# A change to a kernel

A Trainium2 kernel in Tile. Each change is traced through the code before it is run; then its result is given, and at the end why.

## The inputs

From the reference program:

~~~python
D_MODEL = 1024
BATCH = 1
SEQ = 1024
DEPTH = 2
SB_HEADS = 8
SB_HEAD_DIM = 64
SB_WIDTH = SB_HEADS * SB_HEAD_DIM
RET_HEADS = 4
RET_HEAD_DIM = 128
RET_WIDTH = RET_HEADS * RET_HEAD_DIM
EVEN_IN = 3 * SB_WIDTH + 4 * RET_WIDTH
GLA_HEADS = 4
GLA_DK = 128
GLA_DV = 256
GLA_K_WIDTH = GLA_HEADS * GLA_DK
GLA_V_WIDTH = GLA_HEADS * GLA_DV
GLA_GATE_RANK = 16
GLA_GATE_TAU = 16.0
ODD_IN = 2 * GLA_K_WIDTH + 2 * GLA_V_WIDTH + GLA_GATE_RANK
D_FF = 2816
CONV_WIDTH = 3
Q_BLOCK = 128
RET_CHUNK = 128
GLA_CHUNK = 64
ROPE_BASE = 10000.0
EPS = 1e-6
N_EVEN = (DEPTH + 1) // 2
N_ODD = DEPTH // 2
kernel_name = "hybrid_stickbreak_retention_gla_convffn"
_drawn_inputs = setup_inputs
def setup_inputs(seed: int = 0) -> dict:
    key = jax.random.key(seed)
    ks = jax.random.split(key, 20)
    f32 = jnp.float32
    def nrm(k, shape, scale):
        return jax.random.normal(k, shape, f32) * scale
    return {
        'x': nrm(ks[0], (BATCH, SEQ, D_MODEL), 1.0),
        'mix_norm_g': 1.0 + nrm(ks[1], (DEPTH, D_MODEL), 0.02),
        'even_w_in': nrm(ks[2], (N_EVEN, D_MODEL, EVEN_IN), D_MODEL ** -0.5),
        'sb_q_gain': 1.0 + nrm(ks[3], (N_EVEN, SB_HEAD_DIM), 0.02),
        'sb_k_gain': 1.0 + nrm(ks[4], (N_EVEN, SB_HEAD_DIM), 0.02),
        'ret_out_gain': 1.0 + nrm(ks[5], (N_EVEN, RET_HEAD_DIM), 0.02),
        'even_w_out': nrm(ks[6], (N_EVEN, SB_WIDTH + RET_WIDTH, D_MODEL), (SB_WIDTH + RET_WIDTH) ** -0.5),
        'odd_w_in': nrm(ks[7], (N_ODD, D_MODEL, ODD_IN), D_MODEL ** -0.5),
        'gla_w_alpha': nrm(ks[8], (N_ODD, GLA_GATE_RANK, GLA_K_WIDTH), GLA_GATE_RANK ** -0.5),
        'gla_b_alpha': nrm(ks[9], (N_ODD, GLA_K_WIDTH), 0.1),
        'gla_out_gain': 1.0 + nrm(ks[10], (N_ODD, GLA_DV), 0.02),
        'odd_w_out': nrm(ks[11], (N_ODD, GLA_V_WIDTH, D_MODEL), GLA_V_WIDTH ** -0.5),
        'ffn_norm_g': 1.0 + nrm(ks[12], (DEPTH, D_MODEL), 0.02),
        'ffn_w_up': nrm(ks[13], (DEPTH, D_MODEL, 2 * D_FF), D_MODEL ** -0.5),
        'ffn_conv_w': nrm(ks[14], (DEPTH, CONV_WIDTH, D_FF), CONV_WIDTH ** -0.5),
        'ffn_conv_b': nrm(ks[15], (DEPTH, D_FF), 0.01),
        'ffn_w_down': nrm(ks[16], (DEPTH, D_FF, D_MODEL), D_FF ** -0.5),
    }
def setup_inputs(seed=0):
    import zlib
    import numpy as np
    out = dict(_drawn_inputs(seed))
    spreads = {}
    factors = {'sb_q_gain': 8.0,
     'sb_k_gain': 8.0,
     'ret_out_gain': 4.598,
     'gla_b_alpha': 2.909,
     'gla_out_gain': 6.198,
     'ffn_norm_g': 2.784,
     'ffn_conv_b': 7.837}
    for name, (base, spread) in spreads.items():
        noise = np.random.default_rng([zlib.crc32(name.encode()), seed]).standard_normal(out[name].shape)
        drawn = base * np.exp(spread * noise) if base else spread * noise
        out[name] = __import__('jax').numpy.asarray(drawn.astype(out[name].dtype))
    for name, factor in factors.items():
        out[name] = (out[name] * factor).astype(out[name].dtype)
    return out
~~~

## The kernel

This version passes the check below. Parts that the changes do not touch are left out, as marked.

~~~python
import contextlib
import functools
import itertools
import numpy as np
import concourse.bass as bass
import concourse.tile as tile
from concourse import mybir
F32 = mybir.dt.float32
F32R = mybir.dt.float32r
BF16 = mybir.dt.bfloat16
AF = mybir.ActivationFunctionType
ALU = mybir.AluOpType
PSUM = bass.MemoryType.PSUM
P = 128
T = 1024
D = 1024
NC = 8
NF = 22
EPS = 1e-6
HALVES = (slice(0, 512), slice(512, 1024))
class Trunk:
    def __init__(self, nc, tc, a, out):
        self.nc, self.tc, self.a, self.out = nc, tc, a, out
    ORDER = (1, 2, 6, 7, 5, 4, 3)
    def op(self, p):
        return [self.big[p >= 12].tile([P, 512], F32R, tag=f"s{p}{t}", name="op", bufs=1) for t in "hl"]
    def pj(self, name, tag="pj"):
        return self.psum.tile([P, 512], F32, tag=tag, name=name, bufs=2)
    def stat(self, name, tag="st"):
        return self.psum.tile([P, 512], F32, tag=tag, name=name, bufs=1)
    def silu(self, out, x, back):
        nc, tc = self.nc, self.tc
        with tc.high_priority():
            i = nc.scalar.activation(out, x, AF.Silu)
            if back:
                with tc.issue_after(i.ins):
                    nc.scalar.preload_act_table_set("natural_log_exp_and_others")
    def load_weight(self, src, cols=D):
        parts = []
        for o in range(0, cols, 512):
            n = min(512, cols - o)
            raw = self.wp.tile([P, 512], F32, tag="wr", name="wr", bufs=6)[:, :n]
            self.nc.sync.dma_start(raw, src[:, o:o + n])
            parts.append(raw)
        return parts
    def operand(self, x, engine=None):
        nc = self.nc
        n = x.shape[1]
        hi = self.wp.tile([P, 512], F32R, tag="wh", name="wh", bufs=6)[:, :n]
        self.last_hi = nc.scalar.copy(hi, x).ins
        lo = self.wp.tile([P, 512], F32R, tag="wl", name="wl", bufs=6)[:, :n]
        self.last_lo = (engine or nc.gpsimd).tensor_tensor(lo, x, hi.bitcast(F32), op=ALU.subtract).ins
        return hi, lo
    def split_weight(self, src, cols=D):
        return [self.operand(raw) for raw in self.load_weight(src, cols)]
    def unit(self, ps, ops, half, c, m=P, last=NC - 1):
        nc = self.nc
        s = HALVES[half]
        per = NC // len(ops)
        hi, lo = ops[c // per]
        w = slice((c % per) * m, (c % per + 1) * m)
# ... lines 62 to 75 stand in the diff
        for hs in halves:
            for c in range(NC):
# ... lines 78 to 91 stand in the diff
                tb = 2 * tp + k
                o = ps[:, k * 256:(k + 1) * 256]
                t = slice(tb * P, (tb + 1) * P)
                for c in range(NC):
                    hi, lo = ws[c // 2]
                    w = slice((c % 2) * 256, (c % 2 + 1) * 256)
# ... lines 98 to 103 stand in the diff
                                     scale=self.rstd_tok[:, tb:tb + 1])
            yield
    def mean(self, name, x, hi, lo):
        nc = self.nc
        nc.scalar.copy(hi, x)
        nc.vector.tensor_tensor(lo, x, hi.bitcast(F32), op=ALU.subtract)
        ps = self.stat(name)
        nc.tensor.matmul(ps, self.ones_r, hi, start=True, stop=False)
        nc.tensor.matmul(ps, self.ones_r, lo, start=False, stop=True)
        return ps
    def rsqrt(self, out, mean, tmp, k=1.0):
        nc = self.nc
        nc.scalar.activation(out, mean, AF.Ln, scale=k, bias=self.eps)
        nc.scalar.activation(out, out, AF.Exp, scale=-0.5)
        nc.vector.scalar_tensor_tensor(tmp, mean, EPS / k, out, op0=ALU.add, op1=ALU.mult)
        nc.vector.scalar_tensor_tensor(tmp, tmp, -0.5 * k, out, op0=ALU.mult, op1=ALU.mult)
        nc.vector.scalar_tensor_tensor(out, tmp, 1.5, out, op0=ALU.add, op1=ALU.mult)
    def rms(self, pool, mean, n, eps, tag):
        nc = self.nc
        r = pool.tile([P, n], F32, tag=tag, name="rms", bufs=2)
        if isinstance(eps, float):
            nc.vector.tensor_scalar(r, mean, eps, None, op0=ALU.add)
        else:
            nc.vector.tensor_tensor(r, mean, eps.broadcast_to([P, n]), op=ALU.add)
        nc.gpsimd.tensor_tensor(r, r, self.mhalf.broadcast_to([P, n]), op=ALU.pow)
        return r
    def spread(self, ps, r):
        for j in range(r.shape[1]):
            self.nc.tensor.transpose(ps[:, j * P:(j + 1) * P], r[:, j:j + 1].broadcast_to([P, P]), self.ident)
    def norm_begin(self, pool, bufs=1, tags=("ssum0", "ssum1", "nsq")):
# ... lines 134 to 137 left out
    def square_sum(self, h, on_pool=False, add_on_pool=False, halves=(0, 1)):
        nc = self.nc
        add = (nc.gpsimd if add_on_pool else nc.vector).tensor_tensor
        for i in halves:
            s, ssum = HALVES[i], self.ssum[i]
# ... lines 143 to 146 left out
            if self.ntmp is None:
# ... lines 148 to 155 left out
            add(ssum, ssum, sq, op=ALU.add)
    def norm_chunk(self, c, h, gi, **kw):
# ... lines 158 to 160 left out
        g = self.gains[:, gi * NC + c:gi * NC + c + 1]
        hi = self.xs.tile([P, T], F32R, tag="xs", name="xhi", bufs=16)
        nc.scalar.activation(hi, h, AF.Copy, scale=g)
        lo = self.xs.tile([P, T], F32R, tag="xs", name="xlo", bufs=16)
        nc.vector.scalar_tensor_tensor(lo, h, g, hi.bitcast(F32), op0=ALU.mult, op1=ALU.subtract)
        self.xhi.append(hi)
        self.xlo.append(lo)
        self.square_sum(h, **kw)
    def norm_half(self, c, h, gi, half):
        nc = self.nc
        s = HALVES[half]
        if c not in self.xhi:
            self.xhi[c], self.xlo[c] = [self.xs.tile([P, T], F32R, tag="xs", name="x", bufs=16) for _ in range(2)]
        g = self.gains[:, gi * NC + c:gi * NC + c + 1]
        nc.scalar.activation(self.xhi[c][:, s], h[:, s], AF.Copy, scale=g)
        nc.vector.scalar_tensor_tensor(self.xlo[c][:, s], h[:, s], g, self.xhi[c][:, s].bitcast(F32),
                                       op0=ALU.mult, op1=ALU.subtract)
        self.square_sum(h, add_on_pool=True, halves=(half,))
    def norm_end(self):
        nc = self.nc
        ps = self.stat("pt")
        for tb in range(NC):
            nc.tensor.matmul(ps[:, tb:tb + 1], self.ssum[tb // 4][:, tb % 4 * P:(tb % 4 + 1) * P],
                             self.ones_d[:, 0:1], start=True, stop=True)
        self.rstd_tok = self.rms(self.cp, ps[:, :NC], NC, EPS, "rstdt")
        self.rstd = self.cp.tile([P, T], F32, tag="rstd", name="rstd", bufs=1)
        for i, (s, tag) in enumerate(zip(HALVES, ("O", "st"))):
            ps = self.stat("pn", tag)
            self.spread(ps, self.rstd_tok[:, 4 * i:4 * i + 4])
            nc.scalar.copy(self.rstd[:, s], ps)
    def out_left(self, wsrc, d, get, engine, early):
# ... lines 192 to 199 left out
        def add(o, a, b, op=ALU.subtract):
            nc.gpsimd.tensor_tensor(raw[o], raw[a], raw[b], op=op)
        def sums():
# ... lines 203 to 205 left out
            add("21", "11", "21")
            add("s2", "22", "21")
        load("11")
        if early:
            sums()
            yield
        yield operand("11")
        load("12")
        if early:
            add("11", "s2", "11", ALU.add)
            yield
        yield operand("12")
        if not early:
            sums()
        yield operand("s2")
        yield operand("21")
        if not early:
            add("11", "s2", "11", ALU.add)
        yield operand("11")
        yield operand("22")
        add("12", "12", "s2")
        yield operand("12")
    def out_lefts(self, wsrc, ds, n, engine=None, early=False):
        def get(i):
            def f(k):
                if i == 0 and k != "s2" and engine is None and not early:
                    return self.wp.tile([P, 512], F32, tag="wr", name="wr", bufs=6)
# ... lines 233 to 235 left out
        ops = [self.out_left(wsrc, d, get(i), engine, early) for i, d in enumerate(ds)]
        made = [[], []]
        for _ in range(n):
            for i in range(2):
                made[i].append(next(ops[i]))
        return [itertools.chain(m, o) for m, o in zip(made, ops)]
    def out_sum(self, cat, k, c, engine):
        i, j = c, c + 4
        t1, t2 = HALVES
# ... lines 245 to 250 left out
    def out_hi(self, cat, k, c):
        i, j = c, c + 4
        b = cat[i if k in (1, 5, 7) else j][:, HALVES[k in (3, 5, 6)]]
        if k not in self.right[c]:
            self.right[c][k] = self.op(self.slot[c, k])
        return self.nc.scalar.copy(self.right[c][k][0], b).ins
    def out_lo(self, cat, k, c, engine):
        i, j = c, c + 4
        b = cat[i if k in (1, 5, 7) else j][:, HALVES[k in (3, 5, 6)]]
# ... lines 260 to 270 left out
    def out_first(self, cat, res, norm, mm, gate):
# ... lines 272 to 274 left out
        self.right = [{} for _ in range(4)]
        self.slot = {(c, k): o + c for k, o in ((7, 0), (5, 4), (4, 8), (1, 12), (2, 16), (3, 20), (6, 24))
                     for c in range(4)}
# ... lines 278 to 287 left out
        with tc.manual_schedule(engines=self.MANUAL):
            for c in range(4):
                sm(5, c, g)
            next(norm)
            for _ in mm:
                pass
            for c in range(4):
                H(1, c)
            next(norm)
            for c in range(4):
                L(1, c, g if c == 3 else v)
            for _ in norm:
                pass
# ... lines 301 to 303 left out
            next(group)
# ... lines 305 to 323 left out
    def out_group(self, ds, ops, h, res, part, cs=range(4)):
        nc = self.nc
        t1, t2 = HALVES
        banks = {}
        begin = {}
        def product(bank, k):
            lefts = [next(o) for o in ops]
            start = (bank, 0) not in banks
            if start:
                for p in range(2):
                    banks[bank, p] = self.pj("out", {"x": "z", "y": "T", "z": "pj"}[bank])
            order = [(p, c) for c in cs for p in range(2)] if part and k == 1 else \
                [(p, c) for p in range(2) for c in cs]
            for p, c in order:
                ps = banks[bank, p]
                (hi, lo), (bh, bl) = lefts[p], self.right[c][k]
                w = slice(c * P, (c + 1) * P)
# ... lines 341 to 343 left out
        def sums(block, bank, end):
            for p, d in enumerate(ds):
                d, s = d + (4 if block[0] == "2" else 0), HALVES[block[1] == "2"]
                if (block, p) not in begin:
                    begin[block, p] = h[d][:, s] if not part else \
                        self.rr.tile([P, 512], F32, tag="rr", name="rr", bufs=8)
                    nc.sync.dma_start(begin[block, p], res[d][:, s])
                x = begin[block, p]
                i = nc.vector.tensor_tensor(h[d][:, s] if end else x, banks[bank, p], x, op=ALU.add)
                self.last_sum = i.ins
        product("x", 1)
        yield
        sums("11", "x", False)
        yield
# ... lines 358 to 362 left out
        yield
# ... lines 364 to 367 left out
        yield
        product("x", 5)
        sums("22", "x", True)
        product("z", 4)
        sums("21", "z", True)
        product("x", 3)
        sums("12", "x", True)
    def sb_qk(self, gain, pool, key):
        nc = self.nc
        ts = [self.lp.tile([P, T], F32R, tag="L", name="qk", bufs=10) for _ in range(2 + key)]
        rows = slice(0, 64), slice(64, 128)
        def evac(half, ps):
            s = HALVES[half]
# ... lines 381 to 392 stand in the diff
            for hd in range(2):
                own, other = rows[hd], rows[1 - hd]
                t = ts[hd][own, s]
                nc.scalar.copy(t, e[0][own])
                low = ts[2][own, s] if key else ts[hd][other, s]
                nc.gpsimd.tensor_tensor(low, e[0][own], t.bitcast(F32), op=ALU.subtract)
                if key:
                    nc.scalar.copy(ts[hd][other, s], t)
# ... lines 401 to 457 stand in the diff
        def evac(half, ps):
            s = HALVES[half]
            t = pool.tile([P, 512], F32, tag="e0", name="e0", bufs=2)
            u = pool.tile([P, 512], F32, tag="e1", name="e1", bufs=2)
            nc.vector.tensor_tensor(t, ps, self.cos[:, s], op=ALU.mult)
# ... lines 463 to 470 stand in the diff
        dcol = self.cols[:, 20 + h:21 + h]
        gch = float((1.0 - 2.0 ** (-5 - h)) ** 128)
        kz = self.lp.tile([P, T], F32, tag="L", name="kz", bufs=10)
        for s in HALVES:
            tp = self.psum.tile([P, 512], F32, tag="T", name="kzT", bufs=2)
            for j in range(4):
                o = s.start + j * P
                nc.tensor.transpose(tp[:, j * P:(j + 1) * P], k[:, o:o + P], self.ident)
            nc.scalar.activation(kz[:, s], tp, AF.Copy, scale=zeta)
        state = None
        for half, s in enumerate(HALVES):
            sc = self.psum.tile([P, 512], F32, tag="T", name="sc", bufs=2)
            for j in range(4):
# ... lines 484 to 486 left out
            nc.vector.scalar_tensor_tensor(
                st.rearrange("p (a b) -> p a b", b=P), sc.rearrange("p (a b) -> p a b", b=P), dcol,
                self.causal.unsqueeze(1).broadcast_to([P, 4, P]), op0=ALU.mult, op1=ALU.mult)
            ob = self.psum.tile([P, 512], F32, tag="O", name="ro", bufs=1)
            for j in range(4):
                n = half * 4 + j
                js = slice(j * P, (j + 1) * P)
                ns = slice(n * P, (n + 1) * P)
                vn = v[:, n, vc:vc + P]
                nc.tensor.matmul(ob[:, js], vn, st[:, js], start=True, stop=(n == 0))
                if n > 0:
                    nc.tensor.matmul(ob[:, js], state, q[:, ns], start=False, stop=True)
                if n < NC - 1:
                    cb = self.psum.tile([P, 512], F32, tag="z", name="cb", bufs=2)[:, :P]
# ... lines 501 to 504 left out
                    else:
                        nc.vector.scalar_tensor_tensor(new, state, gch, cb, op0=ALU.mult, op1=ALU.add)
                    state = new
            if h == 3 and half == 1:
                sq, o = [com.tile([P, 512], F32, tag="e1", name="e1", bufs=2) for _ in range(2)]
            else:
                sq, o = [pool.tile([P, 512], F32, tag=t, name=t, bufs=1) for t in ("e3", "e5")]
            nc.scalar.activation(sq, ob, AF.Square)
            nc.scalar.activation(o, ob, AF.Copy, scale=self.cols[:, 2:3])
            def norm(s=s, sq=sq, o=o):
# ... lines 515 to 517 left out
                yield
                r = self.rms(pool, ps[:, :4], 4, self.epsxi[:, h:h + 1], "r4")
                yield
# ... lines 521 to 527 left out
            if half == 0:
                for _ in norm():
                    pass
        return norm()
    def gate(self, src, cat, res, pool, norm):
        nc = self.nc
        ps = [self.pj("pj") for _ in range(2)]
        ops = self.split_weight(src)
        self.lefts = self.out_lefts(self.a["wo_e"], (0, 1), 2)
        def mms():
            for c in (0, *range(NC - 1, 0, -1)):
                for half in range(2):
                    self.unit(ps[half], ops, half, c, last=1)
                yield
        mm = mms()
        for _ in range(3):
            next(mm)
        u = [None, None]
        def evac(half, step):
            s = HALVES[half]
            if step == 0:
                t = pool.tile([P, 512], F32, tag="e0", name="e0", bufs=2)
                nc.vector.tensor_tensor(t, ps[half], self.rstd[:, s], op=ALU.mult)
                u[half] = t
                i = nc.scalar.activation(t, t, AF.Silu)
                if half == 1:
                    with self.tc.issue_after(i.ins):
                        nc.scalar.preload_act_table_set("natural_log_exp_and_others")
                return i.ins
            else:
                return nc.vector.tensor_tensor(cat[7][:, s], cat[7][:, s], u[half], op=ALU.mult).ins
        return self.out_first(cat, res, norm, mm, evac)
    def mixer_constants(self, pool, even=True):
# ... lines 561 to 564 left out
        self.ones8 = pool.tile([P, 1], F32, name="ones8")
        self.zeros = pool.tile([P, 1], F32, name="zeros")
        self.ident_bf = pool.tile([P, P], BF16, name="ident_bf")
        self.mneg = pool.tile([P, P], BF16, name="mneg")
        neg = self.wp.tile([P, 512], F32, tag="wr", name="neg", bufs=6)[:, :P]
        nc.sync.dma_start(neg, a["con"][:, 2 * P:])
        nc.vector.tensor_copy(self.ident_bf, self.ident)
        nc.vector.tensor_copy(self.mneg, neg)
        nc.vector.memset(self.bd, 0.0)
        nc.vector.memset(self.bd[0:64, 0:1], 1.0 / 64)
        nc.vector.memset(self.bd[64:128, 1:2], 1.0 / 64)
        nc.vector.memset(self.ones8, 1.0 / 128)
        nc.vector.memset(self.zeros, 0.0)
# ... lines 578 to 614 stand in the diff
                nc.sync.dma_start(self.sin, a["rope"][1])
# ... lines 616 to 646 stand in the diff
        return cat, group
    def gla_block(self, d, half, h):
        c, g = d % 4, self.gains[:, 2 * NC + d:2 * NC + d + 1]
        s = HALVES[half]
        if (d >= 4, half) != (False, 1):
            k = {(False, 0): 1, (True, 0): 2, (True, 1): 3}[d >= 4, half]
            self.direct(c, k, h[:, s], g)
        if (d >= 4, half) == (False, 1):
            self.late.append((h, half))
        else:
            self.square_sum(h, add_on_pool=(d >= 4) != (half == 1), halves=(half,))
    def direct(self, c, k, x, g):
        nc = self.nc
        hi, lo = self.right[c][k] = self.op(self.slot[c, k])
        nc.scalar.activation(hi, x, AF.Copy, scale=g)
        nc.vector.scalar_tensor_tensor(lo, x, g, hi.bitcast(F32), op0=ALU.mult, op1=ALU.subtract)
    def gla_split(self, k, c, x, engine):
        nc = self.nc
        hi, lo = self.right[c][k] = self.op(self.slot[c, k])
        i = nc.scalar.copy(hi, x)
        engine.tensor_tensor(lo, x, hi.bitcast(F32), op=ALU.subtract)
        return i.ins
    def gla_mixed(self, cs, h, keep=()):
        nc = self.nc
        t1, t2 = HALVES
        t = {}
        for i, c in enumerate(cs):
            ga, gb = [self.gains[:, 2 * NC + d:2 * NC + d + 1] for d in (c, c + 4)]
# ... lines 675 to 680 left out
        yield
# ... lines 682 to 688 left out
        for c in cs:
            z, w = t[c][2], h[c + 4][:, t1]
            gb = self.gains[:, 2 * NC + c + 4:2 * NC + c + 5]
            nc.vector.scalar_tensor_tensor(w, w, gb, z, op0=ALU.mult, op1=ALU.subtract)
            self.gla_split(4, c, w, nc.vector)
    def pair_raw(self, u, v):
        raw = {}
        for k, src, s in (("11", u, 0), ("21", v, 0), ("22", v, 1), ("12", u, 1)):
            raw[k] = self.load_weight(src[:, s * 512:(s + 1) * 512], 512)[0]
        return raw
    def project_pair(self, u, v, fin, pool, s2, ahead=False):
        nc = self.nc
        ops = self.up_operands(self.pair_raw(u, v), s2)
        if ahead:
            ops = iter(list(ops))
        banks = {}
        def product(bank, k):
            hi, lo = next(ops)
            start = bank not in banks
            if start:
                banks[bank] = self.psum.tile([P, 512], F32, tag="T" if bank == "z" else "pj", name="pp", bufs=2)
            ps = banks[bank]
            for c in range(4):
                bh, bl = self.right[c][k]
                w = slice(c * P, (c + 1) * P)
# ... lines 714 to 717 left out
        def add(x, y):
            nc.vector.tensor_tensor(y, x, y, op=ALU.add)
            return y
        p, p2, p7 = [pool.tile([P, 512], F32, tag=t, name=t, bufs=1) for t in ("p", "p2", "p7")]
        nc.scalar.copy(p, product("x", 1))
        yield
        fin("11", add(product("y", 2), p))
        yield
        nc.scalar.copy(p2, product("x", 6))
        yield
        nc.scalar.copy(p7, product("z", 7))
        yield
        fin("22", add(product("x", 5), p7))
        yield
        fin("21", add(product("z", 4), p2))
        yield
        fin("12", product("x", 3))
        yield
    def value_operands(self, hp, s):
        a = self.a
        cs = slice(s * 512, (s + 1) * 512)
        u, v = a["wod_v"][2 * hp], a["wod_v"][2 * hp + 1]
        raw = {}
        for k, src in (("11", u[0]), ("21", v[0]), ("22", v[1]), ("12", u[1])):
            raw[k] = self.load_weight(src[:, cs], 512)[0]
        return self.up_operands(raw, self.wp.tile([P, 512], F32, tag="wr", name="ws", bufs=6))
    def gla_values(self, s, ops, vt):
        nc = self.nc
        banks = {}
        def product(bank, k):
            hi, lo = next(ops)
            start = bank not in banks
            if start:
                tag = {"x": "pj", "y": "z", "z": "T"}[bank]
                banks[bank] = [self.psum.tile([P, 512], F32, tag=tag, name="pv", bufs=2) for _ in range(2)]
            for i in range(4):
                ps = banks[bank][i // 2][:, (i % 2) * 256:(i % 2 + 1) * 256]
                t = slice(i * P, (i + 1) * P)
                for j in range(2):
                    bh, bl = self.right[2 * s + j][k]
                    w = slice(j * 256, (j + 1) * 256)
# ... lines 759 to 762 left out
        def out(bank, t, cols, first=False):
            for i in range(4):
# ... lines 765 to 767 left out
                if first and s == 0:
                    nc.scalar.copy(o, ps)
                else:
                    nc.vector.tensor_tensor(o, ps, o, op=ALU.add)
        product("x", 1)
        out("x", 0, 0, True)
        yield
        product("y", 2)
        out("y", 0, 0)
        yield
        product("x", 6)
        out("x", 0, 1, True)
        yield
        product("z", 7)
        out("z", 1, 1, True)
        yield
        product("x", 5)
        out("x", 1, 1)
        yield
        product("z", 4)
        out("z", 0, 1)
        yield
        product("x", 3)
        out("x", 1, 0, True)
    def gla_decay(self, h, ga, pool, fac):
        nc = self.nc
        bias = self.cols[:, 8 + h:9 + h]
        eq, ek = [self.ap.tile([P, T], F32, tag="ac", name=n, bufs=8) for n in ("eq", "ek")]
        for s in HALVES:
            ps = self.stat("al", ("st", "O")[s.start > 0])
            nc.tensor.matmul(ps, self.walpha[:, h * P:(h + 1) * P], ga[:, s], start=True, stop=True)
            l, sp = eq[:, s], ek[:, s]
            nc.scalar.activation(l, ps, AF.Abs, bias=bias)
            nc.vector.tensor_scalar(sp, ps, bias, 0.0, op0=ALU.add, op1=ALU.min)
            nc.scalar.activation(l, l, AF.Exp, scale=-1.0)
            nc.scalar.activation(l, l, AF.Ln, bias=1.0)
            nc.vector.tensor_tensor(sp, l, sp, op=ALU.subtract)
            nc.vector.tensor_tensor_scan(sp, self.reset, sp, 0.0, op0=ALU.mult, op1=ALU.add)
        sp3 = ek.rearrange("p (a b) -> p a b", b=P)
        nc.vector.tensor_tensor(fac[:, :7], sp3[:, :7, 127], sp3[:, :7, 63], op=ALU.subtract)
        nc.vector.tensor_tensor(fac[:, :7], fac[:, :7], sp3[:, 1:, 63], op=ALU.add)
        nc.scalar.activation(fac[:, :7], fac[:, :7], AF.Exp, scale=-1.0 / 16)
        mid = pool.tile([P, NC], F32, tag="mid", name="mid", bufs=2)
        nc.vector.tensor_copy(mid, sp3[:, :, 63])
        nc.vector.tensor_tensor(sp3, sp3, mid.unsqueeze(2).broadcast_to([P, NC, P]), op=ALU.subtract)
        nc.scalar.activation(eq, ek, AF.Exp, scale=-1.0 / 16)
        nc.scalar.activation(ek, ek, AF.Exp, scale=1.0 / 16)
        nc.vector.tensor_tensor(eq, eq, self.rstd, op=ALU.mult)
        nc.gpsimd.tensor_tensor(ek, ek, self.rstd2, op=ALU.mult)
        return eq, ek
    def gla_qk(self, h, eq, ek, pool, s2):
        nc = self.nc
        def fin(block, x):
            s = HALVES[block in ("12", "22")]
            if block[0] == "1":
                nc.vector.scalar_tensor_tensor(eq[:, s], x, float(128.0 ** -0.5), eq[:, s], op0=ALU.mult, op1=ALU.mult)
            else:
                nc.vector.tensor_tensor(ek[:, s], x, ek[:, s], op=ALU.mult)
        for _ in self.project_pair(self.a["wod_t"][h], self.a["wod_t"][4 + h], fin, pool, s2):
            pass
    def gla_gates(self, h, o, pool, s2, later=None):
        nc = self.nc
        def fin(block, x):
            s = HALVES[block in ("12", "22")]
            c = o[block[0] == "2"]
            t = pool.tile([P, 512], F32, tag="p", name="p", bufs=1) if block == "12" else x
            nc.vector.tensor_tensor(t, x, self.rstd[:, s], op=ALU.mult)
# ... lines 835 to 844 left out
    def gla_attend(self, h, q, k, v, fac, pool):
# ... lines 846 to 848 left out
        cat = [self.ap.tile([P, T], F32, tag="ac", name="go", bufs=8) for _ in range(2)]
        for s in HALVES:
            tp = self.psum.tile([P, 512], F32, tag="z", name="gkT", bufs=2)
# ... lines 852 to 856 left out
        for half, s in enumerate(HALVES):
            sc = self.psum.tile([P, 512], F32, tag="T", name="gsc", bufs=2)
# ... lines 859 to 865 left out
            ob = [self.psum.tile([P, 512], F32, tag="z", name="go", bufs=2) for _ in range(2)]
            for j in range(4):
                n = half * 4 + j
                js = slice(j * P, (j + 1) * P)
# ... lines 870 to 877 left out
                    cb = self.psum.tile([P, 512], F32, tag="O", name="gcb", bufs=1)[:, :256]
# ... lines 879 to 902 left out
    def odd_mixer(self, start, dec, outs, res):
        nc, tc, a = self.nc, self.tc, self.a
        def pool(name, side="left"):
            return tc.alloc_tile_pool(name=name, bufs=1, side=side, reuse_waits="tile")
        h, first, mixed, keep = start
        def decay_input():
            raw = self.load_weight(a["wod_a"], P)[0].rearrange("p (c m) -> p c m", m=16)
            w = self.wp.tile([P, 512], F32R, tag="wh", name="wa", bufs=6)[:, :256]
# ... lines 911 to 922 left out
        for _ in mixed:
            pass
        for _ in self.gla_values(0, first, v[0]):
            pass
        t2_hi = self.t2_hi
        for i, (x, half) in enumerate(self.late):
# ... lines 929 to 938 left out
        for _ in self.gla_mixed((2, 3), h):
# ... lines 940 to 950 left out
        nc.vector.tensor_tensor(self.rstd2, self.rstd, self.rstd, op=ALU.mult)
        decay_input()
        work = self.gla_values(1, ops, v[0])
# ... lines 954 to 974 left out
        for h in range(4):
# ... lines 976 to 980 left out
            if h == 2:
                v.append(self.vp.tile([P, NC, 512], F32, tag="v", name="gv", bufs=1))
# ... lines 983 to 996 left out
        cat = []
# ... lines 998 to 1003 left out
        old, self.slot = self.right, dict(zip([(c, k) for k in (1, 2, 3, 6, 7, 5, 4) for c in range(4)], free))
# ... lines 1005 to 1012 left out
        def end():
# ... lines 1014 to 1116 left out
    def ffn_mixed(self, cs, h, gi, tmp):
# ... lines 1118 to 1139 left out
        for c in cs:
# ... lines 1141 to 1143 left out
            last = split(c, 4, z, v)
# ... lines 1145 to 1165 left out
    def ffn_up(self, layer, j, pools, gout, stores, first=None, mid=None, stats=None):
# ... lines 1167 to 1222 left out
    GROUPS = (3, 3, 3, 2)
# ... lines 1224 to 1226 left out
    def load_a(self, g, k, m):
# ... lines 1228 to 1230 left out
        src = self.a["wdn"][self.dlayer, j + (k in ("12", "22"))]
        if k in ("11", "12"):
            t = self.wp.tile([P, 512], F32, tag="wr", name="wr", bufs=6)
# ... lines 1234 to 1237 left out
    def load_b(self, g, k, m):
# ... lines 1239 to 1241 left out
        src = self.gsp[j + (k in ("21", "22"))]
# ... lines 1243 to 1296 left out
    def ffn_down(self, h, after, before_last):
        nc = self.nc
        steps = [(g, k) for g in range(len(self.GROUPS)) for k in self.ORDER]
# ... lines 1300 to 1303 left out
        def multiply(g, k, m, n):
            start, end = m == 0 and k in (1, 2, 7), m == self.GROUPS[g] - 1
# ... lines 1306 to 1343 left out
    def layer(self, cat, group, wout, res, gi, layer, after, final, gsp):
        nc, tc = self.nc, self.tc
        def pool(name, side="left", space=None):
            kw = {} if space is None else {"space": space}
            return tc.alloc_tile_pool(name=name, bufs=1, side=side, reuse_waits="tile", **kw)
# ... lines 1349 to 1367 left out
        begin = self.last_sum
        for _ in self.out_group((2, 3), self.out_lefts(wout, (2, 3), 0, nc.vector), h, res, False):
# ... lines 1370 to 1372 left out
        self.slot = dict(zip([(c, k) for c in range(2) for k in (1, 2, 3, 6, 7, 5, 4)] +
                             [(c, k) for k in (1, 3, 2, 6, 7, 5, 4) for c in (2, 3)], free))
# ... lines 1375 to 1403 left out
        first = [ops, mid, lambda: self.norm_end()]
# ... lines 1405 to 1473 left out
        first = itertools.chain([next(ops) for _ in range(3)], ops)
# ... lines 1475 to 1480 left out
    def run(self):
        nc, tc, a = self.nc, self.tc, self.a
        with tc.tile_pool(name="cp", bufs=1) as self.cp, \
                tc.tile_pool(name="ap", bufs=1) as self.ap, \
                tc.tile_pool(name="wp", bufs=1) as self.wp, \
                tc.tile_pool(name="dp", bufs=1, space=bass.MemoryType.DRAM) as dp:
            self.psum = tc.alloc_tile_pool(name="psm", bufs=1, space=PSUM)
# ... lines 1488 to 1492 left out
            wpre = [self.split_weight(a["we_t"][0])]
# ... lines 1494 to 1502 left out
            ones = self.wp.tile([P, 512], F32, tag="wr", name="ones", bufs=6)[:, :P]
# ... lines 1504 to 1544 left out
def _constants():
# ... lines 1546 to 1554 left out
    rope = np.stack([np.concatenate([cos, cos]), np.concatenate([sin, -sin])]).astype(np.float32)
# ... lines 1556 to 1562 left out
def _layout(i):
    f = {k: np.asarray(v) for k, v in i.items()}
    con, rope, zeta, dcol, epsxi = _constants()
# ... lines 1566 to 1608 left out
~~~

## The check

Each version is built for the chip and then run in the instruction-level simulator with its race detector on. The run must end, and the outputs must be finite and agree with the reference within bounds. A version can fail by a data race, a semaphore race, a deadlock, NaN or inf, wrong values, a read of memory that it has not written, or a refusal by the build. The simulator fills memory that was never written with NaN and refuses most reads of bytes that still belong to an earlier tile. Tile gives a tile its slot at its first write; tiles of one tag take their slots in the order in which the code first writes them, while other ready work may be reordered; a deadlock over slots is found when the kernel is built.

## Change 1, to the kernel above

~~~diff
--- before.py
+++ after.py
@@ -62,14 +62,49 @@
         nc.tensor.matmul(ps[:m], hi[:, w], self.xhi[c][:, s], start=(c == 0), stop=False)
         nc.tensor.matmul(ps[:m], hi[:, w], self.xlo[c][:, s], start=False, stop=False)
         nc.tensor.matmul(ps[:m], lo[:, w], self.xhi[c][:, s], start=False, stop=(c == last))
+    def begin(self, gen):
+        if gen is not None:
+            wait = next(gen, None)
+            if wait is not None:
+                self.pending.append([wait, gen])
+    def tick(self):
+        for x in list(self.pending):
+            x[0] -= 1
+            if x[0] <= 0:
+                x[0] = next(x[1], None)
+                if x[0] is None:
+                    self.pending.remove(x)
+    def flush(self):
+        while self.pending:
+            self.tick()
+    def work(self, gens):
+        gens = list(gens)
+        next(gens[0])
+        for g, ahead in zip(gens, gens[1:] + [None]):
+            for i, _ in enumerate(g):
+                if i == 6 and ahead is not None:
+                    next(ahead)
+                self.tick()
+                yield True
+    def weave(self, attend, work, total):
+        acc = done = 0
+        for w in attend:
+            acc += w
+            while done < acc / total and next(work[0], None):
+                done += 1 / work[1]
+        for _ in work[0]:
+            pass
     def project(self, src, evac, tag="pj"):
         ops = self.split_weight(src)
+        yield
         for half in range(2):
             ps = self.pj("pj", tag)
             for c in range(NC):
                 self.unit(ps, ops, half, c)
-            evac(half, ps)
-    def project_chunks(self, units, w=None, pre=None, halves=((0, 1),)):
+                if c == NC - 1:
+                    self.begin(evac(half, ps))
+                yield
+    def project_chunks(self, units, w=None, halves=((0, 1),)):
         ops = w or [self.split_weight(src) for src, _, _ in units]
         pss = [[self.psum.tile([P, 512], F32, tag=t, name="pj", bufs=2 if t in ("pj", "z", "T") else 1)
                 for t in (tags if isinstance(tags, tuple) else (tags, tags))] for _, _, tags in units]
@@ -78,14 +113,13 @@
                 for op, ps in zip(ops, pss):
                     for half in hs:
                         self.unit(ps[half], op, half, c)
-        if pre is not None:
-            pre()
         for half in range(2):
             for (_, evac, _), ps in zip(units, pss):
-                evac(half, ps[half])
+                self.begin(evac(half, ps[half]))
     def project_tok(self, srcs, vt, tags=()):
         nc = self.nc
         ws = [op for s in srcs for op in self.split_weight(s)]
+        yield
         for tp in range(4):
             ps = self.pj("pv", tags[tp] if tp < len(tags) else "pj")
             for k in range(2):
@@ -98,6 +132,8 @@
                     nc.tensor.matmul(o, self.xhi[c][:, t], hi[:, w], start=(c == 0), stop=False)
                     nc.tensor.matmul(o, self.xhi[c][:, t], lo[:, w], start=False, stop=False)
                     nc.tensor.matmul(o, self.xlo[c][:, t], hi[:, w], start=False, stop=(c == NC - 1))
+                    if c % 2 and (c < NC - 1 or k == 0):
+                        yield
             for k in range(2):
                 tb = 2 * tp + k
                 nc.scalar.activation(vt[:, tb, :], ps[:, k * 256:(k + 1) * 256], AF.Copy,
@@ -381,12 +417,14 @@
             e = [pool.tile([P, 512], F32, tag=t, name=t, bufs=2) for t in ("e0", "e1")]
             nc.vector.tensor_tensor(e[0], ps, self.rstd[:, s], op=ALU.mult)
             nc.scalar.activation(e[1], e[0], AF.Square)
+            yield 2
             st = self.stat("st")
             for j in range(4):
                 nc.tensor.matmul(st[:, 2 * j:2 * j + 2], e[1][:, j * P:(j + 1) * P], self.bd, start=True, stop=True)
             r = self.rms(pool, st[:, :8], 8, EPS, "r8")
+            nc.scalar.copy(e[1].rearrange("p (a b) -> p a b", b=64), r.unsqueeze(2).broadcast_to([P, 8, 64]))
+            yield 6
             st = self.stat("sp")
-            nc.gpsimd.tensor_copy(e[1].rearrange("p (a b) -> p a b", b=64), r.unsqueeze(2).broadcast_to([P, 8, 64]))
             for j in range(4):
                 nc.tensor.transpose(st[:, j * P:(j + 1) * P], e[1][:, j * P:(j + 1) * P], self.ident)
             nc.vector.scalar_tensor_tensor(e[0], e[0], gain, st, op0=ALU.mult, op1=ALU.mult)
@@ -401,57 +439,61 @@
         return evac, ts
     def sb_attend(self, q, k, v, vc, cat, pool):
         nc = self.nc
-        ob = None
+        old, ob = [None, None], [None]
+        def front(qb, hd, b, e, end):
+            qs = slice(qb * P, (qb + 1) * P)
+            n = e - b
+            rows = slice(64 * hd, 64 * hd + 64)
+            z = self.psum.tile([P, 512], F32, tag="z", name="z", bufs=2)[:, :n]
+            nc.tensor.matmul(z, q[hd][:, qs], k[hd][:, b:e], start=True, stop=False)
+            nc.tensor.matmul(z, q[hd][rows, qs], k[2][rows, b:e], start=False, stop=(e != end))
+            if e == end:
+                nc.tensor.matmul(z[:, n - P:], self.ident_bf, self.mneg, start=False, stop=True)
+            r = pool.tile([P, 513], F32, tag="r", name="r", bufs=3)
+            rest = r[:, :n]
+            w = pool.tile([P, 512], F32, tag="w", name="w", bufs=3)[:, :n]
+            nc.scalar.activation(rest, z, AF.Sigmoid, scale=-1.0)
+            nc.scalar.activation(w, z, AF.Sigmoid)
+            if e == end:
+                first = 1.0
+            else:
+                first = r[:, n:n + 1]
+                nc.gpsimd.tensor_copy(first, old[hd][:, 0:1])
+            nc.vector.tensor_tensor_scan(rest[:, ::-1], rest[:, ::-1], self.zeros[:, :n], first,
+                                         op0=ALU.mult, op1=ALU.add)
+            old[hd] = r
+            m = n - (e == end)
+            nc.vector.tensor_tensor(w[:, :m], w[:, :m], r[:, 1:m + 1], op=ALU.mult)
+            return w
+        def back(w, qb, hd, b, e, end):
+            n = e - b
+            if qb % 4 == 0 and hd == 0:
+                ob[0] = self.psum.tile([P, 512], F32, tag="O", name="O", bufs=1)
+            tp = self.psum.tile([P, 512], F32, tag="T", name="T", bufs=2)
+            for j in range(n // P):
+                js = slice(j * P, (j + 1) * P)
+                nc.tensor.transpose(tp[:, js], w[:, js], self.ident)
+            wt = pool.tile([P, 512], F32, tag="wt", name="wt", bufs=2)
+            (nc.vector.tensor_copy if hd else nc.scalar.copy)(wt[:, :n], tp[:, :n])
+            for j in range(n // P):
+                nc.tensor.matmul(ob[0][64 * hd:64 * hd + 64, (qb % 4) * P:(qb % 4 + 1) * P],
+                                 v[:, b // P + j, vc + 64 * hd:vc + 64 * hd + 64], wt[:, j * P:(j + 1) * P],
+                                 start=(e == end and j == 0), stop=(b == 0 and j == n // P - 1))
+            if qb % 4 == 3 and b == 0 and hd == 1:
+                nc.vector.tensor_copy(cat[:, qb * P - 384:qb * P + P], ob[0])
+        steps = []
         for qb in range(NC):
-            qs = slice(qb * P, (qb + 1) * P)
-            if qb % 4 == 0:
-                ob = self.psum.tile([P, 512], F32, tag="O", name="O", bufs=1)
             end = (qb + 1) * P
-            old = [None, None]
-            e = end
-            while e > 0:
-                b = max(0, e - 512)
-                n = e - b
-                wts = []
-                for hd in range(2):
-                    rows = slice(64 * hd, 64 * hd + 64)
-                    z = self.psum.tile([P, 512], F32, tag="z", name="z", bufs=2)[:, :n]
-                    nc.tensor.matmul(z, q[hd][:, qs], k[hd][:, b:e], start=True, stop=False)
-                    nc.tensor.matmul(z, q[hd][rows, qs], k[2][rows, b:e], start=False, stop=(e != end))
-                    if e == end:
-                        nc.tensor.matmul(z[:, n - P:], self.ident_bf, self.mneg, start=False, stop=True)
-                    r = pool.tile([P, 513], F32, tag="r", name="r", bufs=3)
-                    rest = r[:, :n]
-                    l = pool.tile([P, 512], F32, tag="l", name="l", bufs=3)[:, :n]
-                    nc.scalar.activation(rest, z, AF.Sigmoid, scale=-1.0)
-                    nc.scalar.activation(l, z, AF.Sigmoid)
-                    if e == end:
-                        first = 1.0
-                    else:
-                        first = r[:, n:n + 1]
-                        nc.gpsimd.tensor_copy(first, old[hd][:, 0:1])
-                    nc.vector.tensor_tensor_scan(rest[:, ::-1], rest[:, ::-1], self.zeros[:, :n], first,
-                                                 op0=ALU.mult, op1=ALU.add)
-                    old[hd] = r
-                    m = n - (e == end)
-                    nc.vector.tensor_tensor(l[:, :m], l[:, :m], r[:, 1:m + 1], op=ALU.mult)
-                    tp = self.psum.tile([P, 512], F32, tag="T", name="T", bufs=2)
-                    for j in range(n // P):
-                        js = slice(j * P, (j + 1) * P)
-                        nc.tensor.transpose(tp[:, js], l[:, js], self.ident)
-                    wt = pool.tile([P, 512], F32, tag="wt", name="wt", bufs=2)
-                    (nc.vector.tensor_copy if hd else nc.scalar.copy)(wt[:, :n], tp[:, :n])
-                    wts.append(wt)
-                for j in range(n // P):
-                    kb = b // P + j
-                    for hd in range(2):
-                        nc.tensor.matmul(ob[64 * hd:64 * hd + 64, (qb % 4) * P:(qb % 4 + 1) * P],
-                                         v[:, kb, vc + 64 * hd:vc + 64 * hd + 64],
-                                         wts[hd][:, j * P:(j + 1) * P],
-                                         start=(e == end and j == 0), stop=(b == 0 and j == n // P - 1))
-                e = b
-            if qb % 4 == 3:
-                nc.vector.tensor_copy(cat[:, qb * P - 384:qb * P + P], ob)
+            for e in range(end, 0, -512):
+                steps += [(qb, hd, max(0, e - 512), e, end) for hd in range(2)]
+        last = None
+        for x in steps:
+            w = front(*x)
+            if last is not None:
+                back(*last)
+            last = (w, *x)
+            yield x[3] - x[2]
+        back(*last)
     def ret_rope(self, src, pool):
         nc = self.nc
         rot = self.lp.tile([P, T], F32, tag="L", name="rot", bufs=10)
@@ -463,8 +505,7 @@
             nc.vector.tensor_tensor(u[0:64], ps[64:128], self.sin[64:128, s], op=ALU.mult)
             nc.vector.tensor_tensor(u[64:128], ps[0:64], self.sin[0:64, s], op=ALU.mult)
             nc.gpsimd.tensor_tensor(rot[:, s], t, u, op=ALU.add)
-        self.project(src, evac)
-        return rot
+        return rot, self.project(src, evac)
     def ret_attend(self, h, q, k, v, vc, cat, pool, com):
         nc = self.nc
         zeta = self.cols[:, 16 + h:17 + h]
@@ -578,37 +619,36 @@
         self.zeros = self.zeros.broadcast_to([P, 512])
     def even_mixer(self, wpre, res):
         nc, tc, a = self.nc, self.tc, self.a
+        self.pending = []
         cat = [self.ap.tile([P, T], F32, tag="ac", name="cat", bufs=8) for _ in range(NC)]
         def values(com, u, tags=()):
             v = com.tile([P, NC, 256], F32, tag="v", name="v", bufs=2)
-            for _ in self.project_tok([a["we_v"][u, 0], a["we_v"][u, 1]], v, tags):
-                pass
-            return v
+            return v, self.project_tok([a["we_v"][u, 0], a["we_v"][u, 1]], v, tags)
         with tc.tile_pool(name="lp", bufs=1, reuse_waits="tile") as self.lp, \
                 tc.tile_pool(name="com", bufs=1, reuse_waits="tile") as com:
             self.mixer_constants(com)
             with tc.tile_pool(name="sb", bufs=1, reuse_waits="tile") as pool:
-                def qk(p, w=None):
+                def qk(p):
                     (eq, q), (ek, k) = [self.sb_qk(self.cols[:, i:i + 1], com, i) for i in range(2)]
-                    if w is not None:
-                        self.project_chunks([(None, eq, "pj"), (None, ek, "z")], w)
-                    else:
-                        self.project(a["we_t"][p], eq)
-                        self.project(a["we_t"][4 + p], ek)
-                    return q, k
+                    if p == 0:
+                        self.project_chunks([(None, eq, "pj"), (None, ek, "z")], wpre)
+                        return q, k, []
+                    return q, k, [self.project(a["we_t"][p], eq), self.project(a["we_t"][4 + p], ek)]
                 def raw_gate(h):
                     def evac(half, ps):
-                        s = HALVES[half]
-                        nc.vector.tensor_tensor(cat[4 + h][:, s], ps, self.rstd[:, s], op=ALU.mult)
-                    self.project(a["we_t"][16 + h], evac)
-                    for s in HALVES:
+                        c = cat[4 + h][:, HALVES[half]]
+                        nc.vector.tensor_tensor(c, ps, self.rstd[:, HALVES[half]], op=ALU.mult)
                         t = com.tile([P, 512], F32, tag="e1", name="sg", bufs=2)
-                        nc.scalar.activation(t, cat[4 + h][:, s], AF.Sigmoid)
-                        nc.gpsimd.tensor_tensor(cat[4 + h][:, s], cat[4 + h][:, s], t, op=ALU.mult)
+                        nc.scalar.activation(t, c, AF.Sigmoid)
+                        nc.gpsimd.tensor_tensor(c, c, t, op=ALU.mult)
+                    return self.project(a["we_t"][16 + h], evac)
                 def rope(i):
                     return self.ret_rope(a["we_t"][8 + i], com)
-                q, k = qk(0, wpre)
-                v = [values(com, 0, ("T", "T"))]
+                q, k, _ = qk(0)
+                v, work = values(com, 0, ("T", "T"))
+                for _ in self.work([work]):
+                    pass
+                v = [v]
                 self.cos = cat[7]
                 self.sin = com.tile([P, T], F32, tag="sin", name="sin")
                 nc.sync.dma_start(self.cos, a["rope"][0])
@@ -616,31 +656,46 @@
                 nc.vector.tensor_tensor(self.cos, self.cos, self.rstd, op=ALU.mult)
                 nc.vector.tensor_tensor(self.sin, self.sin, self.rstd, op=ALU.mult)
                 for p in range(4):
-                    self.sb_attend(q, k, v[p // 2], (p % 2) * P, cat[p], pool)
+                    self.flush()
+                    attend = self.sb_attend(q, k, v[p // 2], (p % 2) * P, cat[p], pool)
+                    gens = []
                     if p < 3:
-                        q, k = qk(p + 1)
+                        q, k, gens = qk(p + 1)
                     if p % 2 == 0:
-                        v.append(values(com, 1 + p // 2))
+                        x, g = values(com, 1 + p // 2)
+                        v.append(x)
+                        gens.append(g)
                     else:
-                        for h in ((0, 1) if p == 1 else (2,)):
-                            raw_gate(h)
+                        gens += [raw_gate(h) for h in ((0, 1) if p == 1 else (2,))]
+                    if p == 3:
+                        q, g = rope(0)
+                        k, g2 = rope(4)
+                        gens += [g, g2]
+                    self.weave(attend, (self.work(gens), 64 if p < 3 else 48), 72 * P)
                 v = v[2]
-                q, k = rope(0), rope(4)
             with tc.tile_pool(name="ret", bufs=1, reuse_waits="tile") as pool:
                 self.epsxi = pool.tile([P, 4], F32, tag="epsxi", name="epsxi")
                 nc.sync.dma_start(self.epsxi, a["epsxi"])
+                def run(*gens):
+                    for _ in self.work(gens):
+                        pass
                 for h in range(4):
                     if h == 2:
-                        v = values(com, 3)
+                        v, g = values(com, 3)
+                        run(g)
                     elif h == 1:
-                        qn = rope(h + 1)
+                        qn, g = rope(h + 1)
+                        run(g)
                     norm = self.ret_attend(h, q, k, v, (h % 2) * P, cat[4 + h], pool, com)
                     if h % 2 == 0:
-                        qn = rope(h + 1)
+                        qn, g = rope(h + 1)
+                        run(g)
                         list(norm)
-                        k = rope(5 + h)
+                        k, g = rope(5 + h)
+                        run(g)
                     elif h < 3:
-                        k = rope(5 + h)
+                        k, g = rope(5 + h)
+                        run(g)
                         list(norm)
                     q = qn
                 group = self.gate(a["we_t"][19], cat, res, com, norm)
~~~

### Trace

1. The diff, in order.
 - `begin`, `tick`, `flush`, `work`, `weave` are new; they use the Python list `self.pending` and no memory.
 - `project` becomes a generator, with `yield` after the weight split and after each of 2 x 8 units; its evac goes through `begin`.
 - `project_chunks` loses `pre` and calls `self.begin(evac(...))` for two halves and all units.
 - `project_tok` yields inside its loops.
 - `sb_qk.evac` becomes a generator with `yield 2` and `yield 6`; the copy into `e[1]` moves from gpsimd to scalar and ahead of the "sp" `stat`. Tags: e0, e1 (bufs 2), r8 (bufs 2), PSUM tag "st" (bufs 1).
 - `sb_attend` is split into `front` and `back`, one step late; tag "l" is renamed "w" (bufs 3), with r, wt, z, T, O.
 - `ret_rope`, `values`, `raw_gate` and `rope` return generators; `even_mixer` weaves them.

2. Do the generators tolerate `work`? `work` primes `gens[0]` and, at `i == 6`, primes the next one. `project` has 1 + 16 yields. `project_tok` yields 1, then per `tp` 4 for k=0, 3 for k=1 and 1 at the end: 8, so 32 in all. Every body has more than 7, so each successor is primed. Totals: p=0 gives 16+16+32=64; p=1 gives 4 x 16=64; p=2 gives 64; p=3 gives 48. These match `64 if p < 3 else 48`.

3. Does the weave weight agree? Each qb contributes (qb+1)*128 per head; over 8 qb and two heads that is 72*128 = `72 * P`. The trailing `for _ in work[0]` drains the rest. `flush` runs before the next `sb_attend`, so the evac stages that write q and k are emitted before their readers. This closes.

4. `front`/`back` lag. Steps for qb=0: (0,0,0,128,128), then hd=1. For qb=4 (end=640): e=640, b=128 for both heads, then e=128, b=0 for both. `first` at e=128 reads `old[hd][:, 0:1]`, whose tile was set two fronts before. Tag r has 3 buffers: for the fourth r of qb=4 the preceding holders are the r of step 3, and those of steps 2 and 1, and step 1's r goes free once step 3's copy and step 1's own multiply are done. Both are emitted before step 4, so this closes. Tag w: at most two are live, with 3 buffers.

5. O (one buffer): the tile for qb=4 is first written in `back` for qb=4, hd=0, after `back` of qb=3, hd=1 emitted the copy to `cat`. `back` order per head keeps e==end first and b==0 last. The hd=0 and hd=1 outputs start at partitions 0 and 64, different quadrants; the Trainium skill's PSUM page makes groups in different quadrants of one bank independent. This closes.

6. Legality of the moved copy: `nc.scalar.copy(e[1]..., r.unsqueeze(2).broadcast_to(...))` is SBUF to SBUF on ScalarE, [128, 8, 64]. It overwrites `e[1]` after the four matmuls that read it; Tile tracks that write-after-read. No fault.

7. Now the first user of the staged evac: `qk(0)`. It calls `self.project_chunks([(None, eq, "pj"), (None, ek, "z")], wpre)`. The closing loop is `for half in range(2): for (_, evac, _), ps in zip(units, pss): self.begin(evac(half, ps[half]))`. `begin` calls `next(gen, None)`, which runs each evac only up to `yield 2`. No tick lies between the calls. So four first stages are emitted in a row: E1=(eq,0), E2=(ek,0), E3=(eq,1), E4=(ek,1). Each writes its own e0 and e1 from the same pool `com`, since `sb_qk(..., com, i)` passes it for both.

8. Slots: tags e0 and e1 have `bufs=2`. E1 takes slot 0 and E2 slot 1. E3 needs E1's e0 and e1 to be released. Which instruction of E1 reads them last? Its third stage: `nc.tensor.transpose(st[...], e[1][...], self.ident)`, then `scalar_tensor_tensor(e[0], e[0], gain, st, ...)` and the copies and subtractions from `e[0]`. None is emitted yet. A release depends on all accessors, so E3's first write waits for E1's third stage. That alone is harmless, since other ready work may go first.

9. Can E1's third stage go ahead? The ticks come from `for _ in self.work([work])` over `values`. Tick 1 takes all four counts from 2 to 1. Tick 2 takes all to 0, and the loop `for x in list(self.pending)` advances E1, E2, E3, E4 in that order to `yield 6`. Emitted: st(E1), st(E2), st(E3), st(E4). Six ticks later, tick 8 emits sp(E1), sp(E2), sp(E3), sp(E4).

10. Tags of those PSUM tiles: `def stat(self, name, tag="st")` with `bufs=1`. `self.stat("st")` and `self.stat("sp")` differ only in name; both use tag "st", a single slot. Tiles of one tag are first written in code order: st1, st2, st3, st4, sp1, and so on. So sp1 cannot be written before st3.

11. Follow the chain. st3's matmul reads `e[1]` of E3, which `activation(e[1], e[0], AF.Square)` writes. That needs the e1 slot of E1 (and E3's e0 needs the e0 slot of E1). E1's e1 is freed only after sp1's transposes read it. sp1 needs the "st" slot after st3 and st4. Thus st3 waits for E3's e0/e1, which wait for sp1, which waits for st3: a closed cycle. Does E2's slot offer a way out? E2's tiles are held until sp2, which is later still. Does r8 matter? It has 2 buffers, read by the copy in stage two, and adds nothing.

12. Did the old order close it? The old `evac(half, ps)` ran all stages before the next evac, so tag "st" ran st1, sp1, st2, sp2. Later `project` calls have 8 units per half against 2 + 6 ticks, so at most two evacs are pending there; the cycle belongs to `project_chunks`.

13. Weighing: the cycle is fixed by code order and slot counts, is reached in the first `qk(0)`, and no reordering of ready work breaks it. No earlier refusal or race shows in the printed lines. The forecast is a deadlock over the e0/e1 and "st" slots, found at build.

Verdict before the run: it deadlocks (chance of passing: 5 in 100).

### Result

The version deadlocked.

~~~text
DeadlockException: Deadlock detected!
Tile e0_387 (needed by I-389, InstTensorTensor from kernel.py::418) is waiting for a slot of tag 'e0' (without tag= or offset=, a tile's tag is its name) of pool 'com' (bufs=2); all of that tag's slots are held by e0_379, e0_383.
Tile wh_1041 (needed by I-1042, InstTensorCopy from kernel.py::50) is waiting for a slot of tag 'wh' (without tag= or offset=, a tile's tag is its name) of pool 'wp' (bufs=6); all of that tag's slots are held by wh_1029, wh_1033, wh_729, wh_733, wh_828, wh_832.
Tile wr_1939 (needed by I-1940, InstDMACopy from kernel.py::43) is waiting for a slot of tag 'wr' (without tag= or offset=, a tile's tag is its name) of pool 'wp' (bufs=6); all of that tag's slots are held by wr_1037, wr_1039, wr_1639, wr_1641, wr_1738, wr_1740.
Tile pj_862 (needed by I-863, InstMatmult from kernel.py::62) is waiting for a slot of tag 'pj' (without tag= or offset=, a tile's tag is its name) of pool 'psm' (bufs=2); all of that tag's slots are held by pj_280, pj_737.
If the tiles on a line above must be live at the same time, raise bufs= for their tag or give some of them another tag.
  line 1660, in kernel: with tile.TileContext(nc) as tc:
~~~

## Trying a fix

Step 11 found this cycle: `e0_387` at I-389 is E3's tile, and its holders `e0_379` and `e0_383` are E1's and E2's. The first half's stages must be emitted before E3 begins; `project_chunks` alone starts four evacs without a tick.

~~~diff
--- before.py
+++ after.py
@@ -115,4 +115,6 @@
                         self.unit(ps[half], op, half, c)
         for half in range(2):
+            if half:
+                self.flush()
             for (_, evac, _), ps in zip(units, pss):
                 self.begin(evac(half, ps[half]))
~~~

E1 and E2 now fit the two slots of e0, e1 and r8; their "st" tiles are written st1, st2, sp1, sp2, all before E3 begins. E3 and E4 follow the same order through the ticks of `values`. Elsewhere an evac ends before the next, and wh peaks at 2 + 4 = 6 of 6. The risks are a second fault that the first hid, and a left-out caller of `project_chunks` that runs before `self.pending` exists. Chance of passing: 82 in 100.

The patched version read memory that it had not written, or went out of bounds.

~~~text
RuntimeError: Attempt to read data for psum tensor O_1113 (id: 53) accessed memory that's potentially conflicting with
  - O_1010 (line 473, 
~~~

### A second try, on top of the first

The deadlock is gone, and a second fault that it hid now shows. The message, cut after `O_1010 (line 473,`, names two O tiles; line 473, recounted with the two added lines, is the allocation in `back`. Its condition `qb % 4 == 0 and hd == 0` holds twice at qb=4: end is 640, so head 0 has the steps e=640, b=128 and e=128, b=0. The second step replaces the tile, very likely `O_1010` by `O_1113`, and its matmuls have `start=False`, so they add to bytes that `O_1113` never wrote; the first step's sums are lost. Step 5 missed this. The old code allocated before the loop over e. The tile must come once per four query blocks, so `e == end` belongs in the condition.

~~~diff
--- before.py
+++ after.py
@@ -470,5 +470,5 @@
         def back(w, qb, hd, b, e, end):
             n = e - b
-            if qb % 4 == 0 and hd == 0:
+            if qb % 4 == 0 and hd == 0 and e == end:
                 ob[0] = self.psum.tile([P, 512], F32, tag="O", name="O", bufs=1)
             tp = self.psum.tile([P, 512], F32, tag="T", name="T", bufs=2)
~~~

One O tile now serves qb 0 to 3 and one serves qb 4 to 7, and each is copied to `cat` after its last matmul. Per head, the `start=True` step at e=640 precedes the adding step at e=128 on the same tile; the two heads write different quadrants. The copy already tests `b == 0 and hd == 1`, so it runs once per tile. The risk left is a third fault in the woven or later phases. Chance of passing: 88 in 100.

The patched version passed the check.

The pass confirms both mends: the evac cycle and the twice-taken O tile are gone, though the patched version was not run on a chip. The flush cures the deadlock. The second try's words that the first step's sums are lost are false: tag "O" has one slot, so `O_1113` stands on the bytes of `O_1010`, and no printed line of this phase writes them in between. A chip would very likely have added onto the first step's sums there. The added `e == end` leaves the matmuls and their bytes as they were, and what it mends is the tile that the check and Tile track. The flush gives up the staging of the first half's evacs in `project_chunks`, while the second half's stay staged through `values`. The `e == end` mend was run only together with the flush, so it is not proven alone.

## Why change 1 failed

Two rules decide. Tiles of one tag are first written in code order, and a slot is released only after its tile's last access. The first is in the check's slot rule, and the second shows in the message, where E1's and E2's tiles still hold both `e0` slots. The old kernel was safe because every `evac` ran whole before the next began, so "st", `e0` and `e1` were each finished with in turn.

The second rule is that an accumulation must start and finish on one tile. In `back`, the matmuls with `start=False` add to what the same tile already holds, and the simulator refuses such a read of bytes that still belong to an earlier tile. The Trainium skill's PSUM page says that such a matmul adds where the written bit is set and overwrites where it is clear, and that tensors aliasing a bank share the bits. It can therefore pick up sums that another tile left on the same bytes, as it would here with one "O" slot, but nothing in the code asks for those bytes to be kept once the second tile is taken. The old `sb_attend` took `ob` once per four query blocks, before the loop over `e`. Splitting each query block into steps made the test on `qb` and `hd` pass more than once.

On a chip. The build stops while the instructions are being ordered, so no program exists and nothing reaches a chip.

The trace in hindsight. The forecast of a deadlock over the `e0`/`e1` and "st" slots was right; steps 7 to 11 decided it.

Step 5 is false: "This closes." Its order per head, `e == end` first and `b == 0` last, holds, but it never counted the steps at qb=4, hd=0. There are two, and both passed `if qb % 4 == 0 and hd == 0:`. Once the deadlock was cured, the first patched version failed there. With `e == end` added, the patched version passed.

Step 2 says "so 32 in all": with the first yield `project_tok` has 33, 32 after priming; the totals of 64, 64, 64 and 48 stand.

The deadlock by itself settled nothing about the steps after it, as the build stopped first; the later runs did.

To carry over. When a function that ran whole becomes a staged generator, list the first-write order of each tag over all instances started before any tick, and compare it with `bufs`. A tile allocated under a condition also needs a count of how often that condition holds.
